# A change to a kernel

A Trainium2 kernel in Tile for eight cores. Each change is traced through the code before it is run; then its result is given, and at the end why.

## The inputs

From the reference program:

~~~python
D_MODEL = 1024
BATCH = 1
SEQ = 128
DEPTH = 2
DEC_BATCH = 1
DEC_SEQ = 1024
PAST_LEN = 256
GRID_W = 64
N_MIXERS = 2
N_GLA_LAYERS = (DEPTH + N_MIXERS - 1) // N_MIXERS
N_FNET_LAYERS = DEPTH // N_MIXERS
GLA_HEADS = 4
GLA_QK = D_MODEL // 2
GLA_V = D_MODEL
GLA_DK = GLA_QK // GLA_HEADS
GLA_DV = GLA_V // GLA_HEADS
GATE_RANK = 16
GATE_TAU = 16.0
CHUNK = 64
GLA_IN = 2 * GLA_QK + 2 * GLA_V + 2 * GATE_RANK
FNET_GROUPS = 4
FNET_GW = D_MODEL // FNET_GROUPS
FFN_DIM = 2816
CONV_W = 3
EPS = 1e-6
kernel_name = "hybrid_gla_fnet_diffusion_step"
_drawn_inputs = setup_float32
def setup_float32(seed: int = 0) -> dict:
    key = jax.random.key(0)
    ks = jax.random.split(key, 24)
    f32 = jnp.float32
    nrm = lambda k, shape, s: jax.random.normal(k, shape, f32) * s
    D = D_MODEL
    return {
        'x_prompt': nrm(ks[0], (BATCH, SEQ, D), 1.0),
        'x_sample': nrm(ks[1], (DEC_BATCH, DEC_SEQ, D), 1.0),
        'state_gla': nrm(ks[2], (DEC_BATCH, N_GLA_LAYERS, 2, GLA_HEADS, GLA_DK, GLA_DV), 0.5),
        'c': nrm(ks[3], (DEC_BATCH, D), 1.0),
        'c_ctx': nrm(ks[4], (D,), 1.0),
        'norm_mix_g': 1.0 + nrm(ks[5], (DEPTH, D), 0.02),
        'norm_ffn_g': 1.0 + nrm(ks[6], (DEPTH, D), 0.02),
        'w_mod': nrm(ks[7], (DEPTH, D, 6 * D), 0.5 * D ** -0.5),
        'b_mod': nrm(ks[8], (DEPTH, 6 * D), 0.02),
        'gla_w_in': nrm(ks[9], (N_GLA_LAYERS, D, GLA_IN), D ** -0.5),
        'gla_w_g2': nrm(ks[10], (N_GLA_LAYERS, 2, GATE_RANK, GLA_QK), GATE_RANK ** -0.5),
        'gla_b_g': nrm(ks[11], (N_GLA_LAYERS, 2, GLA_QK), 0.1),
        'gla_norm_g': 1.0 + nrm(ks[12], (N_GLA_LAYERS, GLA_DV), 0.02),
        'gla_w_o': nrm(ks[13], (N_GLA_LAYERS, GLA_V, D), GLA_V ** -0.5),
        'fnet_w_in': nrm(ks[14], (N_FNET_LAYERS, D, D), D ** -0.5),
        'fnet_w_o': nrm(ks[15], (N_FNET_LAYERS, D, D), D ** -0.5),
        'ffn_w_up': nrm(ks[16], (DEPTH, D, 2 * FFN_DIM), D ** -0.5),
        'ffn_conv_w': nrm(ks[17], (DEPTH, CONV_W, FFN_DIM), CONV_W ** -0.5),
        'ffn_conv_b': nrm(ks[18], (DEPTH, FFN_DIM), 0.02),
        'ffn_w_down': nrm(ks[19], (DEPTH, FFN_DIM, D), FFN_DIM ** -0.5),
        'final_norm_g': 1.0 + nrm(ks[20], (D,), 0.02),
    }
def setup_float32(seed=0):
    import zlib
    import numpy as np
    out = dict(_drawn_inputs(seed))
    spreads = {}
    factors = {'state_gla': 8.0,
     'norm_ffn_g': 7.225,
     'gla_norm_g': 8.0,
     'ffn_conv_b': 8.0,
     'final_norm_g': 2.946}
    for name, (base, spread) in spreads.items():
        noise = np.random.default_rng([zlib.crc32(name.encode()), seed]).standard_normal(out[name].shape)
        drawn = base * np.exp(spread * noise) if base else spread * noise
        out[name] = __import__('jax').numpy.asarray(drawn.astype(out[name].dtype))
    for name, factor in factors.items():
        out[name] = (out[name] * factor).astype(out[name].dtype)
    return out
def setup_inputs():
    return {k: jnp.asarray(v).astype(jnp.bfloat16) for k, v in setup_float32(0).items()}
~~~

## The kernel

This version passes the check below. Parts that the changes do not touch are left out, as marked.

~~~python
import numpy as np
import ml_dtypes
from concourse import bass, mybir
BF = mybir.dt.bfloat16
F32 = mybir.dt.float32
OP = mybir.AluOpType
AF = mybir.ActivationFunctionType
AX = mybir.AxisListType
ALL = [list(range(8))]
C8 = ("core_a", "core_b", "hbm")
T = 144
FB = [(0, 128), (128, 128), (256, 96)]
def input_shard_spec():
    return {
        "x_prompt": (None, C8, None),
        "x_sample": (None, C8, None),
        "state_gla": (None, None, None, ("core_a", "core_b"), None, "hbm"),
        "c": (None, C8),
        "c_ctx": (C8,),
        "w_mod": (None, C8, None),
        "ffn_conv_w": (None, None, C8),
        "ffn_conv_b": (None, C8),
        "ffn_w_down": (None, C8, None),
    }
def _tables():
    p = np.arange(128)
    ident = np.eye(128)
    blk = (p[:, None] // 64) == (p[None, :] // 64)
    mf = (blk & (p[:, None] <= p[None, :])).astype(np.float64)
    mb = (blk & (p[:, None] >= p[None, :])).astype(np.float64)
    sf = ((p[:, None] <= np.arange(16)[None, :])).astype(np.float64)
    sb = ((p[:, None] >= np.arange(16)[None, :]) & (p[:, None] < 16)).astype(np.float64)
    ones = np.ones((128, 128))
    c = np.arange(256)
    ang = 2 * np.pi * ((c[:, None] * c[None, :]) % 256) / 256
    ccp = (np.cos(ang) / 16).reshape(2, 128, 256).transpose(1, 0, 2).reshape(128, 512)
    scp = (-np.sin(ang) / 16).reshape(2, 128, 256).transpose(1, 0, 2).reshape(128, 512)
    t = np.arange(128)
    a1 = 2 * np.pi * ((t[:, None] * t[None, :]) % 128) / 128
    cx = np.cos(a1) / np.sqrt(128)
    sx = np.sin(a1) / np.sqrt(128)
    small = np.concatenate([ident, ones, mf, mb, sf, sb, ccp, scp, cx, sx], axis=1)
    t = np.arange(512)
    m = np.arange(512)
    big = np.zeros((128, 4, 2, 2, 512))
    for par in range(2):
        a2 = 2 * np.pi * ((t[:, None] * (2 * m + par)[None, :]) % 1024) / 1024
        for cs, fn in enumerate((np.cos, np.sin)):
            big[:, :, par, cs, :] = (fn(a2) / 32).reshape(4, 128, 512).transpose(1, 0, 2)
    return small.astype(ml_dtypes.bfloat16), big.reshape(128, 8192).astype(ml_dtypes.bfloat16)
def kernel(tc, ins, outs):
    nc = tc.nc
    V, S, P, G = nc.vector, nc.scalar, nc.tensor, nc.gpsimd
    ET = mybir.EngineType
    small_np, big_np = _tables()
    small_d = nc.inline_tensor(small_np)
    big_d = nc.inline_tensor(big_np)
    pid = nc.partition_id()
    SYNC = mybir.DependencyInfo(mybir.DependencyClass.Sync, mybir.DependencyReason.DATA)
    with tc.sbuf_pool(name="sb", bufs=1) as sp, tc.psum_pool(name="ps", bufs=8) as pp, \
            tc.manual_schedule(engines={ET.PE, ET.Activation, ET.DVE, ET.SP}):
        def sb(shape, dt=BF, name=None, tag=None, bufs=1):
            return sp.tile(shape, dt, name=name, tag=tag or name, bufs=bufs)
        def ps(dt=F32):
            return pp.tile([128, 512 if dt == F32 else 1024], dt, name="ps", tag="ps")
        def ld(out, in_, eng=None, after=None):
            i = (eng or nc.sync).dma_start(out=out, in_=in_)
            if after is not None:
                tc.add_manual_dep(i.ins, after.ins.name, SYNC)
            return i
        chain = []
        st = {}
        def ldc(out, in_, n=3):
            i = ld(out, in_, after=chain[-n] if len(chain) >= n else None)
            chain.append(i)
            return i
        def coll(dst, src, pat, kind):
            with tc.collective(replica_groups=ALL, shared_outs=[dst], sems=1) as cc:
                (recv,) = cc.sems
                inc = cc.remote_dma_broadcast_einops(dst, src, remote_sem=recv, **{kind: pat})
                cc.wait_inc(recv, inc, acquire=[dst])
        def a2a(dst, src):
            coll(dst, src, "R p S f -> S p R f", "rearrange")
        def ag(dst, src):
            coll(dst, src, "R p f -> S p R f", "repeat")
        def warm(n):
            if n <= 0:
                return
            p = ps()
            for _ in range(n):
                P.matmul(p[:, 0:512], cst[:, 128:256], cst[:, 0:512], start=True, stop=True)
        def TT(o, a, b, op):
            return V.tensor_tensor(o, a, b, op)
        NLE = "natural_log_exp_and_others"
        SIL = "silu_and_others"
        cst = sb([128, small_np.shape[1]], BF, "cst")
        xl = sb([128, 1024], BF, "xl", tag="act", bufs=3)
        xc = sb([16, 1024], BF, "xc", tag="og")
        craw = sb([128, 2], BF, "craw")
        vrows = sb([128, 128], BF, "vrows")
        vrows2 = sb([10, 128], BF, "vrows2")
        cwr = sb([8, 352], BF, "cwr", tag="tmp")
        wm0 = sb([128, 6144], BF, "wm0")
        wqk = sb([128, 8, 1056], BF, "wqk")
        wv = sb([128, 8, 1024], BF, "wv")
        wr = sb([128, 8, 1024], BF, "wr")
        wo = sb([128, 8, 1024], BF, "wo")
# ... lines 108 to 111 left out
        V.memset(w2[:], 0.0)
        G1 = sb([128, 5632], BF, "G1", tag="wu")
        vct = sb([128, 1024], BF, "vct")
        ksct = G1[:, 3200:4224].rearrange("p (a t) -> p a t", a=8)
# ... lines 116 to 118 left out
        V.memset(ssq[:], 1.0)
        wiv = ins["gla_w_in"][0].rearrange("(k p) n -> p k n", p=128)
        wov = ins["gla_w_o"][0].rearrange("(k p) n -> p k n", p=128)
        ld(craw[:, 0:1], ins["c"][0].rearrange("(p a) -> p a", a=1), nc.scalar)
        S.preload_act_table_set(SIL)
        ld(craw[:, 1:2], ins["c_ctx"][:].rearrange("(p a) -> p a", a=1))
# ... lines 125 to 135 left out
        ident = cst[:, 0:128]
# ... lines 137 to 141 left out
        cxT = cst[:, 1568:1696]
        sxT = cst[:, 1696:1824]
# ... lines 144 to 146 left out
        MOD = sb([128, 96, 2], F32, "MOD")
        BM = sb([128, 128], F32, "BM")
        BM2 = sb([128, 64], F32, "BM2")
        mp = sb([128, 96, 2], F32, "mp")
        mall = sb([128, 8, 112], F32, "mall")
        def mods_part(b0, b1, w, cs):
            p = ps()
            for b in range(b0, b1):
                P.matmul(p[:, (b - b0) * 2:(b - b0) * 2 + 2], w[:, (b % 48) * 128 - cs:(b % 48) * 128 + 128 - cs], sc[:], start=True, stop=True)
            return V.tensor_copy(mp[:, b0:b1, :].rearrange("p a b -> p (a b)"), p[:, 0:(b1 - b0) * 2])
        def mods_ag(b0, b1):
            n = (b1 - b0) * 2
            ag(mall[:, :, 0:n], mp[:, b0:b1, :].rearrange("p a b -> p (a b)"))
        def mods_sum(b0, b1):
            n = (b1 - b0) * 2
            mv = MOD[:, b0:b1, :].rearrange("p a b -> p (a b)")
            V.tensor_reduce(mv, mall[:, :, 0:n].rearrange("p r f -> p f r"), AX.X, OP.add)
            TT(MOD[:, b0:b1, :], MOD[:, b0:b1, :], BM[:, b0:b1].unsqueeze(2).to_broadcast([128, b1 - b0, 2]), OP.add)
        ev = mods_part(0, 16, wm0, 0)
        mods_ag(0, 16)
        pt = ps(BF)
# ... lines 168 to 207 left out
        def rstd_of(sqv, w, out, n=1024.0):
            p = ps()
            for k in range(8):
                P.matmul(p[:, 0:w], ones, sqv[:, k, :], start=(k == 0), stop=(k == 7))
            S.activation(out, p[:, 0:w], AF.Ln, bias=epst[:], scale=1.0 / n)
            S.activation(out, out, AF.Exp, scale=-0.5)
        def gain(l, j, goff):
            g = sb([128, 8, 2], F32, f"G{l}{j}")
            b0 = l * 48 + (j + 1) * 8
            V.scalar_tensor_tensor(g[:], MOD[:, b0:b0 + 8, :], 1.0, BM[:, goff:goff + 8].unsqueeze(2).to_broadcast([128, 8, 2]), OP.add, OP.mult)
            b1 = l * 48 + j * 8
            return g, MOD[:, b1:b1 + 8, :]
        mods_sum(0, 16)
        g, bb = gain(0, 0, 96)
# ... lines 222 to 227 left out
        TT(hT[:, :, 128:144], hct[:], bb[:, :, 1:2].to_broadcast([128, 8, 16]), OP.add)
        def proj(w, c0, rhs, nb, evict, group=2, wd=T):
            for b in range(0, nb, group):
                p = ps()
                for i in range(group):
                    for k in range(8):
                        P.matmul(p[:, i * wd:(i + 1) * wd], w[:, k, c0 + (b + i) * 128:c0 + (b + i + 1) * 128], rhs(k), start=(k == 0), stop=(k == 7))
                evict(b, p)
# ... lines 236 to 243 left out
        PP = sb([128, 2, 4 * T + 1], F32, "PP", tag="u")
# ... lines 245 to 260 left out
        KS = G1[:, 1152:2176].rearrange("p (a t) -> p a t", a=8)
        kst = G1[:, 2176:3200].rearrange("p (a t) -> p a t", a=8)
        El = G1[:, 4224:5248].rearrange("p (a t) -> p a t", a=8)
        KSC = G1[:, 5248:5376].rearrange("p (a t) -> p a t", a=8)
# ... lines 265 to 273 left out
        EAB = sb([128, 4, 8, 128], BF, "EAB", tag="yrB")
        E1, E2, Ep, Em = EAB[:, 0], EAB[:, 1], EAB[:, 2], EAB[:, 3]
        Ec1 = sb([128, 8, 16], BF, "Ec1")
        Ec2 = sb([128, 8, 16], BF, "Ec2")
        Ecd = sb([128, 8, 16], BF, "Ecd")
        QS = sb([128, 8, 128], BF, "QS", tag="act", bufs=3)
        W3 = sb([128, 3072], BF, "W3", tag="wd")
        QD, KD, XL = (W3[:, i * 1024:(i + 1) * 1024].rearrange("p (a t) -> p a t", a=8) for i in range(3))
        QC = sb([128, 8, 16], BF, "QC")
        KDC = sb([128, 8, 16], BF, "KDC")
# ... lines 284 to 290 left out
        M_ = lambda o, a, b: TT(o, a, b, OP.mult)
        vt = sb([128, 1024], BF, "vt", tag="act", bufs=3)
        def vproj(b):
            p = ps()
            for i in range(2):
                for k in range(8):
                    P.matmul(p[:, i * T:(i + 1) * T], wv[:, k, (b + i) * 128:(b + i + 1) * 128], hT[:, k, :], start=(k == 0), stop=(k == 7))
            S.copy(f2(vT[:, b:2 + b, :]), p[:, 0:2 * T])
        def GD(z):
            zs, X, PS_, PI_ = zsl[z], (PIz if z == 0 else PSz)[z], PSz[z], PIz[z]
            GT = lambda o, a, b: G.tensor_tensor(o, a, b, OP.subtract)
            for i in range(2):
                GT(Dd[:, zs, 64 * i:64 * i + 64], X[:, :, 64 * i:64 * i + 64], bc(PI_[:, :, 64 * i + 31:64 * i + 32], 64))
            GT(Dl[:, zs, :], X[:, :, 0:128], bc(PI_[:, :, 63:64], 128))
            if z == 1:
                GT(D2[:, zs, :], X[:, :, 0:128], bc(PI_[:, :, 127:128], 128))
                GT(Dc2[:, zs, :], X[:, :, 128:144], bc(PI_[:, :, 143:144], 16))
            else:
                GT(D1[:, zs, :], X[:, :, 0:128], bc(PS_[:, :, 0:1], 128))
                GT(Dc1[:, zs, :], X[:, :, 128:144], bc(PS_[:, :, 128:129], 16))
# ... lines 311 to 341 left out
        pv = ps(BF)
# ... lines 343 to 386 left out
        RS = sb([128, 8, T], BF, "RS")
        proj(wr, 0, hk, 8, lambda b, p: rsb.append(p))
        S.activation(Ep, Dd, AF.Exp, scale=r16)
        S.activation(Em, Dd, AF.Exp, scale=-r16)
# ... lines 391 to 402 left out
        def chain_step(ch, c, eng=V):
            src, dst, u = (c, c + 1, c) if ch % 2 == 0 else (8 - c, 7 - c, 7 - c)
            eng.scalar_tensor_tensor(Sh[ch][:, dst, :], Sh[ch][:, src, :], dcv[ch // 2][:, u, ch % 2:ch % 2 + 1], (UrL, UrC)[ch // 2][:, u, (ch % 2) * 128:(ch % 2) * 128 + 128], OP.mult, OP.add)
        for hs, sgn in ((slice(0, 64), -r16), (slice(64, 128), r16)):
            S.activation(El[:, :, hs], Dl[:, :, hs], AF.Exp, scale=sgn)
        c0 = 0
# ... lines 409 to 431 left out
        def ctx_chain(c0, c1):
            for c in range(c0, c1):
                for ch in range(2, 4):
                    chain_step(ch, c)
            V.tensor_copy(SsC[:, c0:c1, 0:128], Sh[2][:, c0:c1, :])
            V.tensor_copy(SsC[:, 8 - c1:8 - c0, 128:256], Sh[3][:, 9 - c1:9 - c0, :])
        A = sb([128, 8, 128], BF, "A")
# ... lines 439 to 459 left out
        def ctx_prep():
            M_(QC[:, z0, :], qc, Ec1[:, z0, :])
            M_(QC[:, z1, :], qc, Ec2[:, z1, :])
            M_(KDC[:, z0, :], kc, Ecd[:, z0, :])
            M_(KDC[:, z1, :], kc, Ecd[:, z1, :])
        def ctx_qk():
            p = ps()
            for s in range(8):
                P.matmul(p[0:16, s * 16:(s + 1) * 16], KDC[:, s, :], QC[:, s, :], start=True, stop=True)
            for z in range(2):
                TT(Ac[0:16, 4 * z:4 * z + 4, :], p[0:16, 64 * z:64 * z + 64].rearrange("p (h t) -> p h t", h=4), mask16[z][0:16].unsqueeze(1).to_broadcast([16, 4, 16]), OP.mult)
        pt = ps(BF)
# ... lines 472 to 474 left out
        V.tensor_copy(BM2[:, 0:26], pt[:, 0:26])
        V.tensor_copy(BM2[0:96, 26:34], pt[0:96, 26:34])
        for b in range(2):
            V.tensor_scalar(RS[:, b:8:2, :], RS[:, b:8:2, :], BM2[:, 8 + b:9 + b], None, OP.mult)
        SaL, SaC = Sall[:, 0], Sall[:, 1]
        og = sb([128, 8, T], BF, "og")
        osq = W3[:, 0:1152].rearrange("p (a t) -> p a t", a=8)
        xg2 = sb([128, 8, T], F32, "xg2", tag="xg")
        HALF = ((0, 64), (64, 80), (64, 64), (128, 16))
        PARTS = (((0, 64, 0),), ((0, 64, 0), (64, 80, 1)), ((0, 64, 0),), ((0, 16, 1),))
        orstd = sb([128, 4, T], F32, "orstd")
        def o_mm(gr):
            c0, w = HALF[gr]
            p = ps()
            vv, AA, qq, ss, cc = (vct, Ac, QC, SaC, 0) if gr == 3 else (vt, A, QS, SaL, c0)
            for blk in range(8):
                h = blk // 2
                o = p[:, blk * w:(blk + 1) * w]
                for z in range(2):
                    P.matmul(o, vv[:, blk * 128:(blk + 1) * 128], AA[:, 4 * z + h, cc:cc + w], start=(z == 0), stop=False)
                for z in range(2):
                    P.matmul(o, ss[:, blk, z * 128:(z + 1) * 128], qq[:, 4 * z + h, cc:cc + w], start=False, stop=(z == 1))
            pv = p[:, 0:8 * w].rearrange("p (b t) -> p b t", b=8)
            return pv
        def o_sq(gr, pv):
            c0, w = HALF[gr]
            S.activation(osq[:, :, c0:c0 + w], pv, AF.Square)
        def o_norm(gr):
            c0, w = HALF[gr]
            p = ps()
            for h in range(4):
                for a in range(2):
                    P.matmul(p[:, h * w:(h + 1) * w], ones, osq[:, 2 * h + a, c0:c0 + w], start=(a == 0), stop=(a == 1))
            rv = orstd[:, :, c0:c0 + w]
            S.activation(rv, p[:, 0:4 * w].rearrange("p (h t) -> p h t", h=4), AF.Ln, bias=epst[:], scale=1.0 / 256)
            S.activation(rv, rv, AF.Exp, scale=-0.5)
        def o_mul(gr, pv):
            c0, w = HALF[gr]
            ot = sb([128, 8, 80], F32, "ot", tag="tmp")
            for a in range(2):
                TT(ot[:, a:8:2, 0:w], pv[:, a:8:2, :], orstd[:, :, c0:c0 + w], OP.mult)
            TT(og[:, :, c0:c0 + w], ot[:, :, 0:w], RS[:, :, c0:c0 + w], OP.mult)
        def gadd(hf, d0, nd, pv, l, j):
            c0, w = HALF[hf]
            tmp = sb([128, 8, 80], F32, "tmp")
            gt = MOD[:, l * 48 + j * 8 + d0:l * 48 + j * 8 + d0 + nd, :]
            for a, b, g in PARTS[hf]:
                TT(tmp[:, 0:nd, a:b], pv[:, :, a:b], gt[:, :, g:g + 1].to_broadcast([128, nd, b - a]), OP.mult)
            xv = xT[:, d0:d0 + nd, c0:c0 + w]
            st["ev"] = TT(xv, tmp[:, 0:nd, 0:w], xv, OP.add)
            S.activation(sq[:, d0:d0 + nd, c0:c0 + w], xv, AF.Square)
        def proj_half(hf, w_, src, evict):
            c0, w = HALF[hf]
            for d0 in (0, 4):
                nd = 4
                p = ps()
                for i in range(nd):
                    for k in range(8):
                        P.matmul(p[:, i * w:(i + 1) * w], w_[:, k, (d0 + i) * 128:(d0 + i + 1) * 128], src[:, k, c0:c0 + w] if src.shape[2] == T else src[:, k, :], start=(k == 0), stop=(k == 7))
                evict(d0, nd, p[:, 0:nd * w].rearrange("p (d t) -> p d t", d=nd))
        def norm_half(hf, gb, dst, w0=4, w1=0, mid=None):
            c0, w = HALF[hf]
            g, bb = gb
            xgv = xg2[:, :, c0:c0 + w]
            for a, b, q in PARTS[hf]:
                TT(xgv[:, :, a:b], xT[:, :, c0 + a:c0 + b], g[:, :, q:q + 1].to_broadcast([128, 8, b - a]), OP.mult)
            rs = sb([128, T], F32, "rstd", bufs=2)
            warm(w0)
            rstd_of(sq[:, :, c0:c0 + w], w, rs[:, 0:w])
            warm(w1)
            if mid:
                mid()
            TT(xgv, xgv, rs[:, 0:w].unsqueeze(1).to_broadcast([128, 8, w]), OP.mult)
            for a, b, q in PARTS[hf]:
                TT(dst[:, :, a:b], xgv[:, :, a:b], bb[:, :, q:q + 1].to_broadcast([128, 8, b - a]), OP.add)
        def hhalf(hf):
            return sb([128, 8, HALF[hf][1]], BF, f"h{'AB'[hf]}", tag=("vct", "hB")[hf])
        def ffn_in(hf, gb):
            hh = hhalf(hf)
            norm_half(hf, gb, hh)
            w = HALF[hf][1]
            H = sb([128, 8, 8 * w], BF, f"H{'AB'[hf]}", tag=f"H{'AB'[hf]}")
            ag(H[:], f2(hh[:]))
            return H[:].rearrange("p r (k t) -> p r k t", k=8)
        def load_up(l, after=None):
            wu = sb([128, 8, 2, 352], BF, f"wu{l}", tag="wu")
            src = ins["ffn_w_up"][l].rearrange("(k p) n -> p k n", p=128)
            ld(wu[:, :, 0, :], src[:, :, bass.ds(pid * 352, 352)], after=after)
            ld(wu[:, :, 1, :], src[:, :, bass.ds(pid * 352 + 2816, 352)])
            return wu
        def load_down(l):
            wd = sb([128, 3, 1024], BF, f"wd{l}", tag="wd")
            ld(wd[:, 0:2, :], ins["ffn_w_down"][l, 0:256].rearrange("(b p) n -> p b n", p=128))
            ld(wd[0:96, 2, :], ins["ffn_w_down"][l, 256:352, :])
            return wd
        wu0 = load_up(0, evq)
        h0 = sb([128, 1152], BF, "h0", tag="h")
        HB0 = sb([128, 5120], BF, "HB0", tag="HB")
        HA0 = sb([128, 4096], BF, "HA0", tag="HA")
        Hs = {0: HA0[:], 2: HB0[:, 0:4096], 3: HB0[:, 4096:5120]}
        hs = {0: h0[:, 0:512], 2: h0[:, 512:1024], 3: h0[:, 1024:1152]}
        Hk = {g: Hs[g].rearrange("p (r k t) -> p r k t", r=8, k=8) for g in Hs}
        hv = {g: hs[g].rearrange("p (k t) -> p k t", k=8) for g in hs}
        def ffn0_ag(g):
            ag(Hs[g].rearrange("p (r f) -> p r f", r=8), hs[g])
        pvA = o_mm(0)
        o_sq(0, pvA)
# ... lines 582 to 584 left out
        o_sq(2, pvB)
        warm(7)
        o_norm(2)
        warm(1)
        S.activation(Ec1[:, 0:4, :], Dc1[:, 0:4, :], AF.Exp, scale=r16)
        S.activation(Ec2[:, 4:8, :], Dc2[:, 4:8, :], AF.Exp, scale=-r16)
        S.activation(Ecd[:, 0:4, :], Dc1[:, 0:4, :], AF.Exp, scale=-r16)
        S.activation(Ecd[:, 4:8, :], Dc2[:, 4:8, :], AF.Exp, scale=r16)
        o_mul(0, pvA)
        mods_sum(16, 40)
        gb0 = gain(0, 3, 112)
        ga = lambda g: lambda d0, nd, pv: gadd(g, d0, nd, pv, 0, 2)
        proj_half(0, wo, og, ga(0))
        norm_half(0, gb0, hv[0], 0, 0, lambda: o_mul(2, pvB))
        ffn0_ag(0)
        V.memset(Sh[2][:, 0, :], 0.0)
        V.memset(Sh[3][:, 8, :], 0.0)
        ctx_chain(0, 2)
        proj_half(2, wo, og, ga(2))
        norm_half(2, gb0, hv[2], 7, 2, lambda: ctx_chain(2, 4))
        ffn0_ag(2)
        ctx_chain(4, 8)
        ctx_prep()
        a2a(Sall[:, 1], SsC)
        S.copy(fin[:, 0:128], Sh[2][:, 8, :])
        S.copy(fin[:, 128:256], Sh[3][:, 0, :])
        gate = []
        epst2 = ssq[:, 0:1]
        def cwb(l, b):
            n = FB[b][1]
            return [BM2[0:n, 10 + b * 8 + l * 3 + t:11 + b * 8 + l * 3 + t] for t in range(3)] + [BM2[0:n, 16 + b * 8 + l:17 + b * 8 + l]]
        def up_mm(wu, b, w, rhs, out):
            o, n = FB[b]
            for k in range(8):
                P.matmul(out[0:n], wu[:, k, w, o:o + n], rhs(k), start=(k == 0), stop=(k == 7))
        def conv_lat(l, b, p):
            n = FB[b][1]
            w0, w1, w2_, cb_ = cwb(l, b)
            act = sb([128, 8, 64], F32, "act", tag="act", bufs=3)
            src = p[0:n, :].rearrange("p (r t) -> p r t", t=64)
            dst = act[0:n]
            S.activation(dst, src, AF.Identity, bias=cb_, scale=w1)
            V.scalar_tensor_tensor(dst[:, :, 1:64], src[:, :, 0:63], w0, dst[:, :, 1:64], OP.mult, OP.add)
            V.scalar_tensor_tensor(dst[:, :, 0:63], src[:, :, 1:64], w2_, dst[:, :, 0:63], OP.mult, OP.add)
            return act
        def fin_lat(b, act, pg, u):
            n = FB[b][1]
            sa = sb([128, 8, 64], BF, "sa", bufs=2)
            S.activation(sa[0:n], act[0:n], AF.Silu)
            TT(u[0:n, b, :, 0:64], sa[0:n], pg[0:n, :].rearrange("p (r t) -> p r t", t=64), OP.mult)
        def up_lat(l, wu, H, u, bs=(0, 1, 2)):
            for b in bs:
                pa, pg = ps(), ps()
                up_mm(wu, b, 0, lambda k: H[:, :, k, 0:64], pa)
                up_mm(wu, b, 1, lambda k: H[:, :, k, 0:64], pg)
                fin_lat(b, conv_lat(l, b, pa), pg, u)
        def up_ctx(l, wu, H):
            bk = []
            cb = sb([128, 3, 130], F32, "cb", tag="act", bufs=3)
            actc = sb([128, 3, 128], F32, "actc", tag="act", bufs=3)
            V.memset(cb[:, :, 0:130:129], 0.0)
            for b in range(3):
                n = FB[b][1]
                w0, w1, w2_, cb_ = cwb(l, b)
                p = ps()
                for w in range(2):
                    up_mm(wu, b, w, lambda k: H[:, :, k, :], p[:, w * 128:(w + 1) * 128])
                bk.append(p)
                ac, c = actc[0:n, b], cb[0:n, b]
                S.copy(c[:, 1:129], p[0:n, 0:128])
                S.activation(ac, c[:, 1:129], AF.Identity, bias=cb_, scale=w1)
                V.scalar_tensor_tensor(ac, c[:, 0:128], w0, ac, OP.mult, OP.add)
                V.scalar_tensor_tensor(ac, c[:, 2:130], w2_, ac, OP.mult, OP.add)
            return bk, actc
        def fin_ctx(bk, actc, u):
            sac = sb([128, 3, 128], BF, "sac", tag="sa", bufs=2)
            S.activation(sac[:, 0:2], actc[:, 0:2], AF.Silu)
            S.activation(sac[0:96, 2], actc[0:96, 2], AF.Silu)
            for b in range(3):
                n = FB[b][1]
                TT(u[0:n, b, :, 64:80], sac[0:n, b].rearrange("p (r t) -> p r t", t=16), bk[b][0:n, 128:256].rearrange("p (r t) -> p r t", t=16), OP.mult)
        def down_d(hf, wd, u, d, ys, dd, ei):
            wt = HALF[hf][1]
            for i in ((0,) if hf == 0 else (0, 1)):
                nr = 8 if hf == 0 else 4
                p = ps()
                for b, (o, n) in enumerate(FB):
                    P.matmul(p[:, 0:nr * wt], wd[0:n, b, d * 128:(d + 1) * 128], u[0:n, b, 4 * i:4 * i + nr, :].rearrange("p r t -> p (r t)"), start=(b == 0), stop=(b == 2))
                e = (S.copy if hf or ei % 2 else V.tensor_copy)
                e(ys[:, 4 * i:4 * i + nr, dd * wt:(dd + 1) * wt], p[:, 0:nr * wt].rearrange("p (r t) -> p r t", t=wt))
        def sum_piece(hf, yr, d0, l):
            wt = HALF[hf][1]
            p = ps()
            for r in range(8):
                P.matmul(p[:, 0:4 * wt], ident, yr[:, r, :], start=(r == 0), stop=(r == 7))
            gadd(hf, d0, 4, p[:, 0:4 * wt].rearrange("p (d t) -> p d t", d=4), l, 5)
        def sum_tree(yr, d0, l):
            t1 = sb([128, 4, 256], BF, "t1", tag="act", bufs=3)
            t2 = sb([128, 2, 256], F32, "t2", tag="act", bufs=3)
            TT(t1[:], yr[:, 0:4], yr[:, 4:8], OP.add)
            TT(t2[:], t1[:, 0:2], t1[:, 2:4], OP.add)
            TT(t2[:, 0], t2[:, 0], t2[:, 1], OP.add)
            gadd(0, d0, 4, t2[:, 0].rearrange("p (d t) -> p d t", d=4), l, 5)
        def new_u():
            U = sb([128, 3456], BF, "u", tag="u")
            return U[:, 0:1536].rearrange("p (b r t) -> p b r t", b=3, r=8), U[:, 1536:3456].rearrange("p (b r t) -> p b r t", b=3, r=8)
        def ffn(l, wu, wd, uA, uB, HB, HC, mid_down, pre_sum, next_half):
            bk, actc = up_ctx(l, wu, HC)
            mid_down()
            Y = []
            for hf in range(2):
                nm = "AB"[hf]
                w4 = 4 * HALF[hf][1]
                YS = sb([128, 2, 8, w4], BF, f"YS{nm}", tag=f"ys{nm}")
                YR = sb([128, 2, 8, w4], BF, f"YR{nm}", tag=f"yr{nm}")
                Y.append((YS, YR))
            (YSA, YRA), (YSB, YRB) = Y
            for d in range(8):
                down_d(0, wd, uA, d, YSA[:, d // 4], d % 4, d)
                if d == 0:
                    fin_ctx(bk, actc, uB)
                if d % 4 == 3:
                    a2a(YRA[:, d // 4], YSA[:, d // 4])
            S.preload_act_table_set(NLE)
            for d in range(8):
                down_d(1, wd, uB, d, YSB[:, d // 4], d % 4, d)
                if d % 4 == 3:
                    a2a(YRB[:, d // 4], YSB[:, d // 4])
                if d == 0:
                    pre_sum()
                if d == 1:
                    sum_tree(YRA[:, 0], 0, l)
                if d == 5:
                    sum_tree(YRA[:, 1], 4, l)
            next_half(0)
            for i in range(2):
                sum_piece(1, YRB[:, i], 4 * i, l)
            next_half(1)
        fw = sb([128, 8, 1024], BF, "fw", tag="wqk")
        fo = sb([128, 8, 1024], BF, "fo", tag="wo")
        tab = sb([128, 4, 2, 2, 512], BF, "tab", tag="wv")
        wm1 = sb([128, 6144], BF, "wm1", tag="wr")
        fall = sb([128, 8, 256], BF, "fall", tag="yrB")
        def mid_up0():
            ld(wm1[:], ins["w_mod"][1], after=gate[0])
            ld(fw[:], ins["fnet_w_in"][0].rearrange("(k p) n -> p k n", p=128))
            st["wd"] = load_down(0)
            ag(fall[:], fin[:])
            for z in range(2):
                for h in range(4):
                    ld(outs[2][0, 0, z, h].rearrange("k (a d) -> k a d", a=2), fall[:, 2 * h:2 * h + 2, z * 128:(z + 1) * 128])
            ld(tab[:].rearrange("p a b c d -> p (a b c d)"), big_d[:, :])
            ld(cst[:, 544:1824], small_d[:, 544:1824])
        def mid_down0():
            mods_part(40, 48, wm0, 0)
            mods_part(48, 96, wm1, 0)
            mods_ag(40, 96)
        def pre_sum0():
            mods_sum(40, 96)
            st["gb"] = gain(1, 0, 104)
            st["gb2"] = gain(1, 3, 120)
        ur = sb([128, 8, T], BF, "ur", tag="og")
        def fnet_in(hf):
            hh = hhalf(hf)
            norm_half(hf, st["gb"], hh, 0 if hf == 0 else 3, 8)
            c0, w = HALF[hf]
            u_ = sb([128, 8, w], BF, f"us{hf}", tag=("h", "orstd")[hf])
            evs = []
            proj_half(hf, fw, hh, lambda d0, nd, pv: evs.append(S.copy(u_[:, d0:d0 + nd, :], pv)))
            if hf == 1:
                fov = ins["fnet_w_o"][0].rearrange("(k p) n -> p k n", p=128)
                for i in range(2):
                    ld(fo[:, :, 512 * i:512 * i + 512], fov[:, :, 512 * i:512 * i + 512], after=evs[-1])
            a2a(ur[:, :, c0:c0 + w], u_[:])
        uA, uB = new_u()
        Ha = lambda k: Hk[0][:, :, k, :]
        pg, ac = [], []
        def upa(b, w):
            p = ps()
            up_mm(wu0, b, w, Ha, p)
            if w:
                pg.append(p)
            else:
                ac.append(conv_lat(0, b, p))
        upa(0, 0)
        upa(0, 1)
        upa(1, 0)
        ctx_qk()
        upa(1, 1)
        gate.append(S.copy(epst2, epst[:]))
        upa(2, 0)
        pvC = o_mm(3)
        o_sq(3, pvC)
        upa(2, 1)
        o_norm(3)
        o_mul(3, pvC)
        pa, pgb = ps(), ps()
        up_mm(wu0, 0, 0, lambda k: Hk[2][:, :, k, :], pa)
        proj_half(3, wo, og, ga(3))
        up_mm(wu0, 0, 1, lambda k: Hk[2][:, :, k, :], pgb)
        norm_half(3, gb0, hv[3], 0)
        ffn0_ag(3)
        S.preload_act_table_set(SIL)
        for b in range(3):
            fin_lat(b, ac[b], pg[b], uA)
        fin_lat(0, conv_lat(0, 0, pa), pgb, uB)
        up_lat(0, wu0, Hk[2], uB, (1, 2))
        ld(wm0[:, 5120:6144], ins["w_mod"][0, :, 5120:6144])
        mid_up0()
        ffn(0, wu0, st["wd"], uA, uB, Hk[2], Hk[3], mid_down0, pre_sum0, fnet_in)
        uc = sb([128, 128], BF, "uc", tag="QC")
        V.tensor_copy(uc[:].rearrange("p (r t) -> p r t", t=16), ur[:, :, 128:144])
        pt = ps(BF)
        for r in range(8):
            P.transpose(pt[:, r * 128:(r + 1) * 128], ur[:, r, 0:128], ident)
        pt2 = ps(BF)
        P.transpose(pt2[:, 0:128], uc[:], ident)
        uab = sb([128, 2, 512], BF, "uab", tag="A")
        uct = sb([128, 128], BF, "uct", tag="KDC")
        uhi = sb([128, 512], BF, "uhi", tag="tmp")
        S.copy(uhi[:], pt[:, 512:1024])
        TT(uab[:, 0, :], pt[:, 0:512], uhi[:], OP.add)
        TT(uab[:, 1, :], pt[:, 0:512], uhi[:], OP.subtract)
        S.copy(uct[:], pt2[:, 0:128])
        VS0 = sb([128, 8, 2, 64], BF, "VS0", tag="ysA")
        VS1 = sb([128, 8, 2, 80], BF, "VS1", tag="ysB")
        VR0 = sb([128, 8, 2, 64], BF, "VR0", tag="yrA")
        VR1 = sb([128, 8, 2, 80], BF, "VR1", tag="yrB")
        for cs_ in range(2):
            p = ps()
            P.matmul(p[:, 0:128], uct[:], (cxT, sxT)[cs_], start=True, stop=True)
            V.tensor_copy(VS1[:, :, cs_, 64:80], p[:, 0:128].rearrange("p (r t) -> p r t", t=16))
        f3 = lambda ap: ap.rearrange("p r a t -> p r (a t)")
        for par, VS, VR in ((0, VS0, VR0), (1, VS1, VR1)):
            for cs_ in range(2):
                p = ps()
                for t in range(4):
                    P.matmul(p[:], uab[:, par, t * 128:(t + 1) * 128], tab[:, t, par, cs_, :], start=(t == 0), stop=(t == 3))
                ev = (V.tensor_copy if cs_ else S.copy)(VS[:, :, cs_, 0:64], p[:].rearrange("p (r t) -> p r t", t=64))
            a2a(f3(VR[:]), f3(VS[:]))
        wu1 = load_up(1, ev)
        wd1 = load_down(1)
        fT = sb([128, 8, T], BF, "fT", tag="RS")
        for par, VR in ((0, VR0), (1, VR1)):
            w = 64 if par == 0 else 80
            for g0 in ((0,) if par == 0 else (0, 2)):
                ng = 4 if par == 0 else 2
                p = ps()
                for gi in range(ng):
                    for o in range(2):
                        n = 0
                        for tb, cs_ in ((ccT, 0), (scT, 1)):
                            for c in range(2):
                                P.matmul(p[:, (gi * 2 + o) * w:(gi * 2 + o + 1) * w], tb[:, c, o * 128:(o + 1) * 128], VR[:, 2 * (g0 + gi) + c, cs_, :], start=(n == 0), stop=(n == 3))
                                n += 1
                pv = p[:, 0:2 * ng * w].rearrange("p (b t) -> p b t", t=w)
                (S.copy if par == 0 or g0 else V.tensor_copy)(fT[:, 2 * g0:2 * g0 + 2 * ng, par:128:2], pv[:, :, 0:64])
                if par:
                    S.copy(fT[:, 2 * g0:2 * g0 + 2 * ng, 128:144], pv[:, :, 64:80])
        proj_half(0, fo, fT, lambda d0, nd, pv: gadd(0, d0, nd, pv, 1, 2))
        HA1 = ffn_in(0, st["gb2"])
        proj_half(1, fo, fT, lambda d0, nd, pv: gadd(1, d0, nd, pv, 1, 2))
        HB1 = ffn_in(1, st["gb2"])
        S.preload_act_table_set(SIL)
        def final(hf):
            c0, w = HALF[hf]
            yT = sb([128, 8, w], BF, f"yT{hf}", tag=("vct", "hB")[hf])
            xgv = xg2[:, :, c0:c0 + w]
            TT(xgv, xT[:, :, c0:c0 + w], BM2[:, 0:8].unsqueeze(2).to_broadcast([128, 8, w]), OP.mult)
            rs = sb([128, T], F32, "rstd", bufs=2)
            rstd_of(sq[:, :, c0:c0 + w], w, rs[:, 0:w])
            TT(yT[:], xgv, rs[:, 0:w].unsqueeze(1).to_broadcast([128, 8, w]), OP.mult)
            pt = ps(BF)
            for k in range(8):
                P.transpose(pt[0:w, k * 128:(k + 1) * 128], yT[:, k, :], ident)
            yl = sb([80, 1024], BF, f"yl{hf}", tag="og" if hf == 0 else "RS")
            S.copy(yl[0:w, 0:512], pt[0:w, 0:512])
            V.tensor_copy(yl[0:w, 512:1024], pt[0:w, 512:1024])
            ya = sb([w, 8, 1024], BF, f"ya{hf}", tag="wv" if hf == 0 else "wqk")
            ag(ya[:], yl[0:w, :])
            ov = outs[1][0].rearrange("(r p) d -> p r d", p=128)
            ld(ov[c0:c0 + 64], ya[0:64])
            if hf == 1:
                ld(outs[0][0].rearrange("(r p) d -> p r d", p=16), ya[64:80])
        uA1, uB1 = new_u()
        up_lat(1, wu1, HA1, uA1)
        up_lat(1, wu1, HB1, uB1)
        ffn(1, wu1, wd1, uA1, uB1, HB1[:, :, :, 0:64], HB1[:, :, :, 64:80], lambda: None, lambda: None, final)
~~~

## The check

Each version is built for the chip and then run in the instruction-level simulator with its race detector on. The run must end, and the outputs must be finite and agree with the reference within bounds. A version can fail by a data race, a semaphore race, a deadlock, NaN or inf, wrong values, a read of memory that it has not written, or a refusal by the build. The simulator fills memory that was never written with NaN and refuses most reads of bytes that still belong to an earlier tile. Tile gives a tile its slot at its first write; tiles of one tag take their slots in the order in which the code first writes them, while other ready work may be reordered; a deadlock over slots is found when the kernel is built.

## Change 1, to the kernel above

~~~diff
--- before.py
+++ after.py
@@ -42,11 +42,12 @@
     small = np.concatenate([ident, ones, mf, mb, sf, sb, ccp, scp, cx, sx], axis=1)
     t = np.arange(512)
     m = np.arange(512)
-    big = np.zeros((128, 4, 2, 2, 512))
+    big = np.zeros((128, 4, 2, 2, 2, 256))
     for par in range(2):
         a2 = 2 * np.pi * ((t[:, None] * (2 * m + par)[None, :]) % 1024) / 1024
         for cs, fn in enumerate((np.cos, np.sin)):
-            big[:, :, par, cs, :] = (fn(a2) / 32).reshape(4, 128, 512).transpose(1, 0, 2)
+            v = (fn(a2) / 32).reshape(4, 128, 8, 2, 32).transpose(1, 0, 3, 2, 4).reshape(128, 4, 2, 256)
+            big[:, :, :, par, cs, :] = v
     return small.astype(ml_dtypes.bfloat16), big.reshape(128, 8192).astype(ml_dtypes.bfloat16)
 def kernel(tc, ins, outs):
     nc = tc.nc
@@ -546,7 +547,7 @@
                 mid()
             TT(xgv, xgv, rs[:, 0:w].unsqueeze(1).to_broadcast([128, 8, w]), OP.mult)
             for a, b, q in PARTS[hf]:
-                TT(dst[:, :, a:b], xgv[:, :, a:b], bb[:, :, q:q + 1].to_broadcast([128, 8, b - a]), OP.add)
+                st["hC"] = TT(dst[:, :, a:b], xgv[:, :, a:b], bb[:, :, q:q + 1].to_broadcast([128, 8, b - a]), OP.add)
         def hhalf(hf):
             return sb([128, 8, HALF[hf][1]], BF, f"h{'AB'[hf]}", tag=("vct", "hB")[hf])
         def ffn_in(hf, gb):
@@ -650,12 +651,16 @@
                 for w in range(2):
                     up_mm(wu, b, w, lambda k: H[:, :, k, :], p[:, w * 128:(w + 1) * 128])
                 bk.append(p)
+                S.copy(cb[0:n, b, 1:129], p[0:n, 0:128])
+                S.activation(actc[0:n, b], cb[0:n, b, 1:129], AF.Identity, bias=cb_, scale=w1)
+            return bk, actc, cb
+        def conv_ctx(l, actc, cb):
+            for b in range(3):
+                n = FB[b][1]
+                w0, w1, w2_, cb_ = cwb(l, b)
                 ac, c = actc[0:n, b], cb[0:n, b]
-                S.copy(c[:, 1:129], p[0:n, 0:128])
-                S.activation(ac, c[:, 1:129], AF.Identity, bias=cb_, scale=w1)
                 V.scalar_tensor_tensor(ac, c[:, 0:128], w0, ac, OP.mult, OP.add)
                 V.scalar_tensor_tensor(ac, c[:, 2:130], w2_, ac, OP.mult, OP.add)
-            return bk, actc
         def fin_ctx(bk, actc, u):
             sac = sb([128, 3, 128], BF, "sac", tag="sa", bufs=2)
             S.activation(sac[:, 0:2], actc[:, 0:2], AF.Silu)
@@ -670,7 +675,7 @@
                 p = ps()
                 for b, (o, n) in enumerate(FB):
                     P.matmul(p[:, 0:nr * wt], wd[0:n, b, d * 128:(d + 1) * 128], u[0:n, b, 4 * i:4 * i + nr, :].rearrange("p r t -> p (r t)"), start=(b == 0), stop=(b == 2))
-                e = (S.copy if hf or ei % 2 else V.tensor_copy)
+                e = (S.copy if (hf and not (i and d == 7)) or ei % 2 else V.tensor_copy)
                 e(ys[:, 4 * i:4 * i + nr, dd * wt:(dd + 1) * wt], p[:, 0:nr * wt].rearrange("p (r t) -> p r t", t=wt))
         def sum_piece(hf, yr, d0, l):
             wt = HALF[hf][1]
@@ -688,9 +693,8 @@
         def new_u():
             U = sb([128, 3456], BF, "u", tag="u")
             return U[:, 0:1536].rearrange("p (b r t) -> p b r t", b=3, r=8), U[:, 1536:3456].rearrange("p (b r t) -> p b r t", b=3, r=8)
-        def ffn(l, wu, wd, uA, uB, HB, HC, mid_down, pre_sum, next_half):
-            bk, actc = up_ctx(l, wu, HC)
-            mid_down()
+        def ffn(l, wu, wd, uA, uB, HB, HC, pre_sum, next_half):
+            bk, actc, cb = up_ctx(l, wu, HC)
             Y = []
             for hf in range(2):
                 nm = "AB"[hf]
@@ -702,6 +706,8 @@
             for d in range(8):
                 down_d(0, wd, uA, d, YSA[:, d // 4], d % 4, d)
                 if d == 0:
+                    conv_ctx(l, actc, cb)
+                if d == 1:
                     fin_ctx(bk, actc, uB)
                 if d % 4 == 3:
                     a2a(YRA[:, d // 4], YSA[:, d // 4])
@@ -722,18 +728,23 @@
             next_half(1)
         fw = sb([128, 8, 1024], BF, "fw", tag="wqk")
         fo = sb([128, 8, 1024], BF, "fo", tag="wo")
-        tab = sb([128, 4, 2, 2, 512], BF, "tab", tag="wv")
+        tab = sb([128, 4, 2, 2, 2, 256], BF, "tab", tag="wv")
         wm1 = sb([128, 6144], BF, "wm1", tag="wr")
         fall = sb([128, 8, 256], BF, "fall", tag="yrB")
+        fov = ins["fnet_w_o"][0].rearrange("(k p) n -> p k n", p=128)
         def mid_up0():
             ld(wm1[:], ins["w_mod"][1], after=gate[0])
             ld(fw[:], ins["fnet_w_in"][0].rearrange("(k p) n -> p k n", p=128))
             st["wd"] = load_down(0)
+            ld(fo[:, :, 0:512], fov[:, :, 0:512])
+            ld(fo[:, :, 512:1024], fov[:, :, 512:1024], after=st["hC"])
+            tv = tab[:].rearrange("p a b c d e -> p (a b c d e)")
+            for i in range(2):
+                ld(tv[:, 4096 * i:4096 * i + 4096], big_d[:, 4096 * i:4096 * i + 4096])
             ag(fall[:], fin[:])
             for z in range(2):
                 for h in range(4):
                     ld(outs[2][0, 0, z, h].rearrange("k (a d) -> k a d", a=2), fall[:, 2 * h:2 * h + 2, z * 128:(z + 1) * 128])
-            ld(tab[:].rearrange("p a b c d -> p (a b c d)"), big_d[:, :])
             ld(cst[:, 544:1824], small_d[:, 544:1824])
         def mid_down0():
             mods_part(40, 48, wm0, 0)
@@ -751,10 +762,11 @@
             u_ = sb([128, 8, w], BF, f"us{hf}", tag=("h", "orstd")[hf])
             evs = []
             proj_half(hf, fw, hh, lambda d0, nd, pv: evs.append(S.copy(u_[:, d0:d0 + nd, :], pv)))
-            if hf == 1:
-                fov = ins["fnet_w_o"][0].rearrange("(k p) n -> p k n", p=128)
-                for i in range(2):
-                    ld(fo[:, :, 512 * i:512 * i + 512], fov[:, :, 512 * i:512 * i + 512], after=evs[-1])
+            if hf == 0:
+                st["wu1"] = load_up(1, evs[-1])
+                st["wd1"] = load_down(1)
+            else:
+                warm(7)
             a2a(ur[:, :, c0:c0 + w], u_[:])
         uA, uB = new_u()
         Ha = lambda k: Hk[0][:, :, k, :]
@@ -788,47 +800,51 @@
         for b in range(3):
             fin_lat(b, ac[b], pg[b], uA)
         fin_lat(0, conv_lat(0, 0, pa), pgb, uB)
-        up_lat(0, wu0, Hk[2], uB, (1, 2))
+        up_lat(0, wu0, Hk[2], uB, (1,))
+        mid_down0()
+        up_lat(0, wu0, Hk[2], uB, (2,))
         ld(wm0[:, 5120:6144], ins["w_mod"][0, :, 5120:6144])
         mid_up0()
-        ffn(0, wu0, st["wd"], uA, uB, Hk[2], Hk[3], mid_down0, pre_sum0, fnet_in)
+        ffn(0, wu0, st["wd"], uA, uB, Hk[2], Hk[3], pre_sum0, fnet_in)
         uc = sb([128, 128], BF, "uc", tag="QC")
         V.tensor_copy(uc[:].rearrange("p (r t) -> p r t", t=16), ur[:, :, 128:144])
-        pt = ps(BF)
-        for r in range(8):
-            P.transpose(pt[:, r * 128:(r + 1) * 128], ur[:, r, 0:128], ident)
+        nid = sb([128, 128], BF, "nid", tag="Ec1")
+        V.tensor_scalar(nid[:], ident, -1.0, None, OP.mult)
+        uab = sb([128, 2, 512], BF, "uab", tag="A")
+        uct = sb([128, 128], BF, "uct", tag="KDC")
+        for sg, mt in enumerate((ident, nid[:])):
+            p = ps()
+            for r in range(4):
+                P.matmul(p[:, r * 128:(r + 1) * 128], ur[:, r, 0:128], ident, start=True, stop=False)
+                P.matmul(p[:, r * 128:(r + 1) * 128], ur[:, 4 + r, 0:128], mt, start=False, stop=True)
+            (V.tensor_copy if sg else S.copy)(uab[:, sg, :], p[:])
         pt2 = ps(BF)
         P.transpose(pt2[:, 0:128], uc[:], ident)
-        uab = sb([128, 2, 512], BF, "uab", tag="A")
-        uct = sb([128, 128], BF, "uct", tag="KDC")
-        uhi = sb([128, 512], BF, "uhi", tag="tmp")
-        S.copy(uhi[:], pt[:, 512:1024])
-        TT(uab[:, 0, :], pt[:, 0:512], uhi[:], OP.add)
-        TT(uab[:, 1, :], pt[:, 0:512], uhi[:], OP.subtract)
-        S.copy(uct[:], pt2[:, 0:128])
+        warm(2)
         VS0 = sb([128, 8, 2, 64], BF, "VS0", tag="ysA")
         VS1 = sb([128, 8, 2, 80], BF, "VS1", tag="ysB")
         VR0 = sb([128, 8, 2, 64], BF, "VR0", tag="yrA")
         VR1 = sb([128, 8, 2, 80], BF, "VR1", tag="yrB")
-        for cs_ in range(2):
-            p = ps()
-            P.matmul(p[:, 0:128], uct[:], (cxT, sxT)[cs_], start=True, stop=True)
-            V.tensor_copy(VS1[:, :, cs_, 64:80], p[:, 0:128].rearrange("p (r t) -> p r t", t=16))
         f3 = lambda ap: ap.rearrange("p r a t -> p r (a t)")
-        for par, VS, VR in ((0, VS0, VR0), (1, VS1, VR1)):
+        for hf, VS, VR in ((0, VS0, VR0), (1, VS1, VR1)):
             for cs_ in range(2):
                 p = ps()
-                for t in range(4):
-                    P.matmul(p[:], uab[:, par, t * 128:(t + 1) * 128], tab[:, t, par, cs_, :], start=(t == 0), stop=(t == 3))
-                ev = (V.tensor_copy if cs_ else S.copy)(VS[:, :, cs_, 0:64], p[:].rearrange("p (r t) -> p r t", t=64))
+                for par in range(2):
+                    for t in range(4):
+                        P.matmul(p[:, par * 256:par * 256 + 256], uab[:, par, t * 128:(t + 1) * 128], tab[:, t, hf, par, cs_, :], start=(t == 0), stop=(t == 3))
+                (V.tensor_copy if cs_ else S.copy)(VS[:, :, cs_, 0:64].rearrange("p r (j a) -> p a r j", a=2), p[:].rearrange("p (a r j) -> p a r j", a=2, r=8))
             a2a(f3(VR[:]), f3(VS[:]))
-        wu1 = load_up(1, ev)
-        wd1 = load_down(1)
+            if hf == 0:
+                S.copy(uct[:], pt2[:, 0:128])
+                for cs_ in range(2):
+                    p = ps()
+                    P.matmul(p[:, 0:128], uct[:], (cxT, sxT)[cs_], start=True, stop=True)
+                    V.tensor_copy(VS1[:, :, cs_, 64:80], p[:, 0:128].rearrange("p (r t) -> p r t", t=16))
         fT = sb([128, 8, T], BF, "fT", tag="RS")
-        for par, VR in ((0, VR0), (1, VR1)):
-            w = 64 if par == 0 else 80
-            for g0 in ((0,) if par == 0 else (0, 2)):
-                ng = 4 if par == 0 else 2
+        def chdft(hf, VR):
+            c0, w = HALF[hf]
+            for g0 in ((0,) if hf == 0 else (0, 2)):
+                ng = 4 if hf == 0 else 2
                 p = ps()
                 for gi in range(ng):
                     for o in range(2):
@@ -838,10 +854,12 @@
                                 P.matmul(p[:, (gi * 2 + o) * w:(gi * 2 + o + 1) * w], tb[:, c, o * 128:(o + 1) * 128], VR[:, 2 * (g0 + gi) + c, cs_, :], start=(n == 0), stop=(n == 3))
                                 n += 1
                 pv = p[:, 0:2 * ng * w].rearrange("p (b t) -> p b t", t=w)
-                (S.copy if par == 0 or g0 else V.tensor_copy)(fT[:, 2 * g0:2 * g0 + 2 * ng, par:128:2], pv[:, :, 0:64])
-                if par:
-                    S.copy(fT[:, 2 * g0:2 * g0 + 2 * ng, 128:144], pv[:, :, 64:80])
+                S.copy(fT[:, 2 * g0:2 * g0 + 2 * ng, c0:c0 + w], pv)
+        wu1, wd1 = st["wu1"], st["wd1"]
+        warm(4)
+        chdft(0, VR0)
         proj_half(0, fo, fT, lambda d0, nd, pv: gadd(0, d0, nd, pv, 1, 2))
+        chdft(1, VR1)
         HA1 = ffn_in(0, st["gb2"])
         proj_half(1, fo, fT, lambda d0, nd, pv: gadd(1, d0, nd, pv, 1, 2))
         HB1 = ffn_in(1, st["gb2"])
@@ -854,19 +872,23 @@
             rs = sb([128, T], F32, "rstd", bufs=2)
             rstd_of(sq[:, :, c0:c0 + w], w, rs[:, 0:w])
             TT(yT[:], xgv, rs[:, 0:w].unsqueeze(1).to_broadcast([128, 8, w]), OP.mult)
-            pt = ps(BF)
-            for k in range(8):
-                P.transpose(pt[0:w, k * 128:(k + 1) * 128], yT[:, k, :], ident)
-            yl = sb([80, 1024], BF, f"yl{hf}", tag="og" if hf == 0 else "RS")
-            S.copy(yl[0:w, 0:512], pt[0:w, 0:512])
-            V.tensor_copy(yl[0:w, 512:1024], pt[0:w, 512:1024])
-            ya = sb([w, 8, 1024], BF, f"ya{hf}", tag="wv" if hf == 0 else "wqk")
-            ag(ya[:], yl[0:w, :])
-            ov = outs[1][0].rearrange("(r p) d -> p r d", p=128)
-            ld(ov[c0:c0 + 64], ya[0:64])
-            if hf == 1:
-                ld(outs[0][0].rearrange("(r p) d -> p r d", p=16), ya[64:80])
+            yl = sb([80, 2, 512], BF, f"yl{hf}", tag="og" if hf == 0 else "RS")
+            ya = sb([w, 2, 8, 512], BF, f"ya{hf}", tag="wv" if hf == 0 else "wqk")
+            for i in range(2):
+                pt = ps(BF)
+                for k in range(4):
+                    P.transpose(pt[0:w, k * 128:(k + 1) * 128], yT[:, 4 * i + k, :], ident)
+                (V.tensor_copy if i else S.copy)(yl[0:w, i], pt[0:w, 0:512])
+            with tc.collective(replica_groups=ALL, shared_outs=[ya[:, 0], ya[:, 1]], sems=2) as cc:
+                inc = [cc.remote_dma_broadcast_einops(ya[:, i], yl[0:w, i], remote_sem=cc.sems[i], repeat="R p f -> S p R f") for i in range(2)]
+                for i in range(2):
+                    cc.wait_inc(cc.sems[i], inc[i], acquire=[ya[:, i]])
+            for i in range(2):
+                ov = outs[1][0].rearrange("(r p) d -> p r d", p=128)
+                ld(ov[c0:c0 + 64, :, 512 * i:512 * i + 512], ya[0:64, i])
+                if hf == 1:
+                    ld(outs[0][0].rearrange("(r p) d -> p r d", p=16)[:, :, 512 * i:512 * i + 512], ya[64:80, i])
         uA1, uB1 = new_u()
         up_lat(1, wu1, HA1, uA1)
         up_lat(1, wu1, HB1, uB1)
-        ffn(1, wu1, wd1, uA1, uB1, HB1[:, :, :, 0:64], HB1[:, :, :, 64:80], lambda: None, lambda: None, final)
+        ffn(1, wu1, wd1, uA1, uB1, HB1[:, :, :, 0:64], HB1[:, :, :, 64:80], lambda: None, final)
~~~

### Trace

1. The hunks in order.
 - `_tables`: `big` becomes `[128, 4, 2, 2, 2, 256]` (t, half, parity, cos/sin, column). It still holds 8192 columns.
 - `norm_half`: keeps its last add as `st["hC"]`.
 - `up_ctx`/`conv_ctx`: the two DVE taps move out of `up_ctx`; `cb` and `actc` (tag `act`, 3 slots) live longer.
 - `down_d`: one eviction, `hf=1, i=1, d=7`, moves to DVE.
 - `ffn`: loses `mid_down`; runs `conv_ctx` at d=0 and `fin_ctx` at d=1.
 - `mid_up0`: also loads `fo` (tag `wo`) and `tab` (tag `wv`) in halves; the `tab` load moves before `ag(fall)`.
 - `fnet_in`: loads `wu1` and `wd1` in half 0 and warms in half 1.
 - Main line: `mid_down0()` now stands between two `up_lat` calls.
 - FNet: the transposes and add/subtract become matmuls with `ident` and `nid` (tag `Ec1`); the sequence DFT is split by token half; `chdft` is a function.
 - `final`: two transposes, two broadcasts on two semaphores, split stores.

2. `big` and its use. `reshape(4, 128, 8, 2, 32).transpose(1, 0, 3, 2, 4)` makes m = 64r + 32·hf + j. The frequency is 2m + par = 128r + 64·hf + 2j + par. The eviction writes `VS[..., 0:64]` viewed as `(j a)` with a = par, so slot 2j + par of half hf goes to rank r. For r=0, hf=0, j=0, par=1 this is frequency 1, at slot 1. For r=7, hf=1, j=31, par=1 it is 896 + 64 + 63 = 1023, at slot 63. `chdft` writes `fT[..., c0:c0 + w]`: 0:64, then 64:144, whose last 16 columns are the prompt. The split agrees with `HALF`.

3. PSUM groups in the DFT. Parity 0 runs its four matmuls on columns 0:256 to completion, then parity 1 starts on 256:512. The Trainium skill's PSUM page says `first_mm` clears the bits of the whole bank but not the data. Parity 0 issues no matmul after that clear, so its sums stay. The same holds for the `ident`/`nid` pairs: each 128-column group ends before the next starts. Closed by `start=(t == 0), stop=(t == 3)` inside the `par` loop.

4. `nid` is 128 × 2 = 256 bytes, as is `Ec1` at 8 × 16 × 2. The last reader of `Ec1` is `ctx_prep`, well before. `nid` is written by `V.tensor_scalar(nid[:], ident, -1.0, ...)` before the second matmul pass. It closes. The result is lo + hi, then lo − hi, accumulated in fp32, as before.

5. Does `conv_ctx` still precede its readers? `up_ctx` writes `cb[:, :, 1:129]` and `actc`; the memset writes the two border columns. `conv_ctx` at d=0 updates `actc`; `fin_ctx` at d=1 reads it. `uB[..., 64:80]` is written at d=1, and `down_d(1, ...)` starts only after the first loop of eight. The three banks in `bk` are held over two `down_d(0, ...)` trips, which take one bank each, so eight suffice. It closes.

6. `mid_down0()` has moved. The new main line reads `up_lat(0, wu0, Hk[2], uB, (1,))`, `mid_down0()`, `up_lat(0, wu0, Hk[2], uB, (2,))`, `ld(wm0[:, 5120:6144], ...)`, `mid_up0()`. What does `mid_down0` read? `mods_part(40, 48, wm0, 0)` reads `w[:, (b % 48) * 128:...]`: b=40 gives 5120:5248 and b=47 gives 6016:6144. Those are the columns that the `ld(wm0[:, 5120:6144], ...)` two lines later fills. Whether an earlier load also filled them lies in lines left out.

7. `mods_part(48, 96, wm1, 0)` reads `wm1`: b=48 gives columns 0:128, b=72 gives 3072:3200, b=95 gives 6016:6144. Who writes `wm1`? The tile is made by `wm1 = sb([128, 6144], BF, "wm1", tag="wr")`, and its one write is `ld(wm1[:], ins["w_mod"][1], after=gate[0])` inside `mid_up0`. That function is defined after every left-out line, and its only call is the `mid_up0()` two lines below the new `mid_down0()`.

8. Could an earlier call supply the data? Before the change the order was `ld(wm0...)`, `mid_up0()`, then `ffn`, which called `up_ctx` and then `mid_down()`. So every write preceded the read in code order. Now the 48 matmuls on `wm1` are traced before the load. Could scheduling save it? Dependencies follow trace order: the load traced later is a write after the matmuls' read, so it must come after them, not before. PE and SP are also in `manual_schedule`.

9. What does the read meet? A tile gets its slot at its first write, and `wm1` has had none. The `wr` slot is still that of the old `wr` weights, last used by `proj(wr, 0, hk, 8, ...)`. The matmuls therefore read a tile that was never written, in bytes that belong at best to an earlier tile. If the builder instead made the readers wait for a slot that only the later load takes, the load would wait on the readers and a cycle would appear; the plainer description is a read of unwritten memory.

10. The remaining places, briefly.
 - `fo` takes the `wo` slot after `proj_half(3, wo, og, ga(3))`, whose reads are traced earlier. `st["hC"]` is then the add of `norm_half(3, ...)`, already set.
 - `tab` takes the `wv` slot; no printed read of `wv` follows `vproj`.
 - `wu1` waits on `evs[-1]` in half 0, after the last reads of `wu0` in `up_ctx`; `wd1` follows the last `down_d` of layer 0.
 - `ffn(1, ...)` passes nine arguments for nine parameters.
 - `mods_ag(40, 96)` sends 112 columns, the width of `mall`.

11. In `final`, each broadcast has its own semaphore, `cc.sems[i]`, and its own half of `ya`. Each half of `yl` is written by its own copy, and the stores index columns `512 * i:512 * i + 512`. Four transposes fill 512 bf16 columns, an even count at unit step, which is the form in which the Trainium skill's PSUM page says each element lands at its own address. It closes.

12. Weighing. The DFT split, the context convolution and the final broadcast all hold. The `wm1` read ahead of its only load is certain on every schedule, and the likely `wm0` tail read shares its cause. The forecast is failure by reading a tile that nothing has written yet; a build-time cycle over the `wr` slot is the less likely form, and NaN from the `wm0` tail comes behind that.

Verdict before the run: it reads memory that it has not written, or goes out of bounds (chance of passing: 3 in 100).

### Result

The version read memory that it had not written, or went out of bounds.

~~~text
concourse.bass_interp.WorkerFailure: Worker process crashed during simulation: 1 (exit code 1), 2 (exit code 1), 3 (exit code 1), 4 (exit code 1), 5 (exit code 1), 6 (exit code 1), 7 (exit code 1), 8 (exit code 1)
Worker 1 raised RuntimeError: Attempt to read data for sbuf tensor wm0_118 (id: 13) accessed memory that's uninitialized
(The other workers' errors are in this exception's `raised`, and on stderr.)
~~~

## Trying a fix

Step 6 found this: `wm0_118` in worker 1's message is `wm0`, whose columns 5120:6144 `mods_part(40, 48, wm0, 0)` reads ahead of their load. Steps 7 and 8 find the same slip on `wm1`. Both loads must be traced before `mid_down0()`, which stays between the two `up_lat` calls.

~~~diff
--- before.py
+++ after.py
@@ -801,9 +801,9 @@
             fin_lat(b, ac[b], pg[b], uA)
         fin_lat(0, conv_lat(0, 0, pa), pgb, uB)
+        ld(wm0[:, 5120:6144], ins["w_mod"][0, :, 5120:6144])
+        mid_up0()
         up_lat(0, wu0, Hk[2], uB, (1,))
         mid_down0()
         up_lat(0, wu0, Hk[2], uB, (2,))
-        ld(wm0[:, 5120:6144], ins["w_mod"][0, :, 5120:6144])
-        mid_up0()
         ffn(0, wu0, st["wd"], uA, uB, Hk[2], Hk[3], pre_sum0, fnet_in)
         uc = sb([128, 128], BF, "uc", tag="QC")
~~~

Both weight reads now follow their loads in trace order. The loads of `mid_up0` reuse slots whose printed readers stand before `fin_lat`, `st["hC"]` is already set, and neither `up_lat` call touches those tiles. No tile is added, and `ag(fall[:], fin[:])` again precedes `mods_ag(40, 96)`. The main risk is a second fault that the early stop hid, in the sequence DFT or the two-semaphore broadcast of `final`; passing is likely. Chance of passing: 84 in 100.

The patched version passed the check.

The run confirms that tracing both loads ahead of `mid_down0()` closes the fault, and it shows no second one; the patched version was not run on a chip. The patch cures the fault and keeps `mid_down0()` between the two `up_lat` calls. It moves all of `mid_up0()`, although of its transfers only the `wm1` load had to precede. That load and the `wm0` load were not tested apart, so neither move alone is proven.

## Why change 1 failed

The rule comes from the message: bytes must be written before they are read. Dependencies follow trace order, so a load traced later cannot supply the read. Before change 1, `ffn` called `mid_down()` after both loads, which protected the same matmuls. A chip would be harmed too, by the code: the matmuls would use whatever the SBUF held, and layer 0's last modulation and all of layer 1's would be wrong.

The trace in hindsight. The forecast was right. Step 6 left open whether an earlier load filled 5120:6144, because lines are left out; the message names `wm0` but no columns, and with the patch that passed it shows that at least part of that range was still unwritten. The run stopped before the `wm1` read of steps 7 and 8; in the patched version `mid_up0()` precedes `mid_down0()`. Step 12 put `wm1` first and the `wm0` tail behind it ("NaN from the `wm0` tail comes behind that"). The true order is the reverse: `mods_part(40, 48, wm0, 0)` is issued first, and it met a refused read of uninitialized bytes, not NaN. Step 9's guess at a cycle over the `wr` slot did not occur: the build went through and the simulation ran. Three smaller statements were false and did not bear on the verdict. Step 1 gives `final` two transposes, but each call still issues eight, now four into each of two PSUM tiles. Step 1 also says that the eviction at `hf=1, i=1, d=7` moves to DVE, but `ei` is `d`, so `ei % 2` is 1 there and the line still picks `S.copy`; the `down_d` hunk changes nothing. Step 7 puts `mid_up0()` two lines below the new `mid_down0()`; it is three lines below.

To carry over. When a consumer such as `mid_down0()` is moved earlier, list every buffer range it reads that a load fills, here columns 5120:6144 of `wm0` and all of `wm1`, and check that each load is traced before its new place.
